# A change to a kernel

A Trainium2 kernel in raw Bass. Each change is traced through the code before it is run; then its result is given, and at the end why.

## The inputs

From the reference program:

~~~python
D_MODEL = 1024
BATCH = 1
SEQ = 512
DEPTH = 1
MIX_WIDTH = D_MODEL
ATT_WIDTH = MIX_WIDTH // 2
RWKV_WIDTH = MIX_WIDTH - ATT_WIDTH
HD_ATT = 64
H_ATT = ATT_WIDTH // HD_ATT
HD_RWKV = 64
H_RWKV = RWKV_WIDTH // HD_RWKV
Q_LORA = 256
KV_LATENT = 128
IDX_HEADS = 8
IDX_DIM = 64
TOPK_MAX = 256
Q_BLOCK = 128
NUM_BUCKETS = 32
MAX_DISTANCE = 128
DECAY_LORA = 64
AAA_LORA = 64
GATE_LORA = 160
GN_EPS = 64e-5
ATT_COLS = Q_LORA + KV_LATENT + IDX_DIM + IDX_HEADS
RWKV_COLS = 3 * RWKV_WIDTH + DECAY_LORA + AAA_LORA + GATE_LORA
IN_COLS = ATT_COLS + RWKV_COLS
D_FF = -(-8 * D_MODEL // 768) * 256
NORM_EPS = 1e-6
DEPTH_2 = 2
CHUNK = 64
RMS_EPS = 1e-6
D_FF_2 = 2816
POOL_WINDOWS = (2, 4, 8, 16)
POOL_GROUP = D_MODEL // 8
POOL_WIDTH = POOL_GROUP * len(POOL_WINDOWS)
FOX_HEADS = 8
FOX_HEAD_DIM = D_MODEL // (2 * FOX_HEADS)
FOX_WIDTH = FOX_HEADS * FOX_HEAD_DIM
AB_IN = POOL_WIDTH + 3 * FOX_WIDTH + FOX_HEADS
AB_MIX = POOL_WIDTH + FOX_WIDTH
MLA_HEADS = 16
MLA_V = 64
def setup_inputs(seed=0):
    out = dict(first_inputs(seed))
    for name, value in second_inputs(seed + 1).items():
        if name != "x":
            out[name + "_2"] = value
    return out
def setup_inputs(seed=0):
    import zlib
    import numpy as np
    out = dict(_drawn_inputs(seed))
    spreads = {}
    factors = {'mix_post_norm': 2.98,
     'ffn_post_norm': 3.696,
     'q_norm': 4.289,
     'kv_norm': 4.446,
     'idx_k_norm': 4.831,
     'w_decay_up': 8.0,
     'a0': 3.581,
     'k_k': 8.0,
     'k_a': 3.007,
     'ln_x_gain': 4.314,
     'ln_x_bias': 8.0,
     'mla_q_norm_2': 8.0,
     'mla_kv_norm_2': 8.0}
    for name, (base, spread) in spreads.items():
        noise = np.random.default_rng([zlib.crc32(name.encode()), seed]).standard_normal(out[name].shape)
        drawn = base * np.exp(spread * noise) if base else spread * noise
        out[name] = __import__('jax').numpy.asarray(drawn.astype(out[name].dtype))
    for name, factor in factors.items():
        out[name] = (out[name] * factor).astype(out[name].dtype)
    return out
~~~

## The kernel

This version passes the check below. Parts that the changes do not touch are left out, as marked.

~~~python
import math
from collections import namedtuple
from contextlib import ExitStack
import numpy as np
import concourse.bass as bass
from concourse import mybir
F32 = mybir.dt.float32
F32R = mybir.dt.float32r
I32 = mybir.dt.int32
ALU = mybir.AluOpType
ACT = mybir.ActivationFunctionType
AX = mybir.AxisListType
# ... lines 13 to 74 left out
        self.slots, self.before, self.parts, self.count, self.half = [], [], [], [], []
# ... lines 76 to 108 left out
class Core:
# ... lines 110 to 124 left out
        self.banks = ctx.enter_context(nc.psum_tensor("bank", [P, 8, 512], F32))
        self.bank = [self.banks[:, i, :] for i in range(8)]
# ... lines 127 to 140 left out
    def keep_clock(self, pe, bank, n):
        for _ in range(n):
            pe.matmul(bank[:, 0:P], self.k("ident"), self.k("ident"), start=True, stop=True)
# ... lines 144 to 170 left out
        self.K, self.src, self.dst, self.bank = K, src, dst, bank
# ... lines 172 to 184 left out
        K, d = self.K, self.dst
# ... lines 186 to 193 left out
        K = self.K
        K.nc.scalar.activation(K.warm[:, :], K.k("eps")[:, 0:1], ACT.Sqrt)
class Rstd:
    def __init__(self, K, st, tag, bank, out, width, sums=None):
        self.K, self.bank, self.out, self.width, self.sums = K, bank, out, width, sums
# ... lines 199 to 202 left out
        K = self.K
# ... lines 204 to 211 left out
        K = self.K
# ... lines 213 to 221 left out
    def __init__(self, K, st, gain, exact=False):
        self.K, self.gain, self.exact = K, gain, exact
        self.s_sq, self.s_hh, self.s_lo, self.s_acc = st.sems("next_squared", "next_high", "next_low", "next_squares_added")
    def scalar(self, k):
        K = self.K
# ... lines 227 to 231 left out
        K = self.K
# ... lines 233 to 237 left out
        K = self.K
# ... lines 239 to 245 left out
class PostNorm:
    def __init__(self, K, st, coef, acc, sq):
        self.K, self.coef, self.acc, self.sq, self.col = K, coef, acc, sq, st.sb("post_col", [P, TB])
# ... lines 249 to 251 left out
        K = self.K
# ... lines 253 to 256 left out
    def sums(self, pe, prev):
        K = self.K
        pe.wait_ge(prev.s_acc, 1)
        pe.wait_ge(prev.done[0], prev.done[1] - 2)
        for m, x in enumerate([self.acc] + list(self.sq)):
            if m:
                if m == 1:
                    K.keep_clock(pe, K.bank[0], 2)
# ... lines 265 to 268 left out
        K.keep_clock(pe, K.bank[0], 3)
# ... lines 270 to 274 left out
        K = self.K
# ... lines 276 to 281 left out
        K = self.K
# ... lines 283 to 287 left out
        K = self.K
# ... lines 289 to 291 left out
        self.K, self.coef = K, coef
# ... lines 293 to 296 left out
        K, act = self.K, self.K.nc.scalar
# ... lines 298 to 306 left out
        K = self.K
# ... lines 308 to 313 left out
        K, c = self.K, self.coef(KD - 1)
# ... lines 315 to 329 left out
        K, last, ones = self.K, (KD - 1) % 2, self.K.k("ones")
# ... lines 331 to 347 left out
        K = self.K
# ... lines 349 to 355 left out
        self.K, self.coef, self.gain, self.shift = K, coef, gain, shift
# ... lines 357 to 359 left out
        K = self.K
        for col, bank, s, first in ((K.post_inv, 5, self.s_post, None), (K.next_inv, 7, self.s_norm, self.s_inv)):
# ... lines 362 to 367 left out
        K, v = self.K, self.K.nc.vector
# ... lines 369 to 379 left out
        K = self.K
        act.wait_ge(self.s_u, 1)
        K.nc.scalar.activation(K.next_inv, K.next_inv, ACT.Sqrt, bias=K.k("eps")[:, 0:1], scale=1.0 / D).then_inc(self.s_root, 1)
# ... lines 383 to 386 left out
        K, v = self.K, self.K.nc.vector
# ... lines 388 to 401 left out
class Split:
    def __init__(self, K, sec, st, first, defer=None, post=None, source=None, mix=None):
        self.K, self.nc, self.defer, self.source = K, K.nc, defer, source
# ... lines 405 to 407 left out
        self.mix = MixNorm(K, st, *mix) if mix else None
        self.pieces = K.plan.segments[first]["n0"] if (defer or source or mix) and not self.prev else None
        if defer or mix:
# ... lines 411 to 421 left out
        if source or mix:
# ... lines 423 to 425 left out
        K, s = self.K, self.K.plan.segments[name]
# ... lines 427 to 438 left out
        K, s = self.K, self.K.plan.segments[name]
# ... lines 440 to 451 left out
    def mix_scalar(self, act, name):
        K, c = self.K, self.nc.scalar.copy
# ... lines 454 to 457 left out
        for j in range(4):
            part = slice(2 * j * WC, 2 * (j + 1) * WC)
            c(self.wh[:, n % 2, part], K.raw(n)[:, part]).then_inc(self.s_wh, 1)
            if j == 1:
                self.mix.root(act)
        act.drain().then_inc(K.high_done, 1)
        for k in range(KD):
            if k == 1:
                self.high(act, name, 1)
            self.mix.high(act, k, self.hh[:, k, :]).then_inc(self.s_hh, 1)
    def mix_pool(self, pool):
        K = self.K
# ... lines 470 to 476 left out
    def mix_vector(self, dve, name):
        K = self.K
        self.mix.new_squares(dve)
        self.mix.inverse(dve)
        for k in range(KD + 1):
            if k < KD:
                self.mix.update(dve, k)
            if k:
                dve.wait_ge(self.s_hh, k)
                self.mix.low(self.hl[:, k - 1, :], self.hh[:, k - 1, :], k - 1).then_inc(self.s_hl, 1)
# ... lines 487 to 490 left out
        K, source, c = self.K, self.source, self.nc.scalar.copy
# ... lines 492 to 502 left out
        K, source, v = self.K, self.source, self.nc.vector
# ... lines 504 to 522 left out
        K, s = self.K, self.K.plan.segments[name]
# ... lines 524 to 531 left out
    def sums(self, pe):
        if self.post:
            self.post.sums(pe, self.prev)
        if self.mix:
            self.mix.spread(pe)
    def features_scalar(self, act, name=None):
        K = self.K
# ... lines 539 to 553 left out
        K, v = self.K, self.nc.vector
# ... lines 555 to 579 left out
        K = self.K
# ... lines 581 to 583 left out
        K = self.K
# ... lines 585 to 588 left out
        K = self.K
# ... lines 590 to 598 left out
    def features_pool(self, pool):
        K = self.K
# ... lines 601 to 607 left out
        if self.mix:
            self.mix_pool(pool)
    def feature(self, pe, k, wait, cols=slice(0, T)):
        if wait and self.mix:
# ... lines 612 to 679 left out
    def __init__(self, K, name, hidden=False):
        self.K, self.st, self.parts, self.act = K, stage(K, name), [], None
# ... lines 682 to 740 left out
    def __init__(self, K, st, name, first, at=0, count=None, rows=(6, 7), turned=5):
        self.K, self.nc, self.name, self.first = K, K.nc, name, first
# ... lines 743 to 748 left out
        K = self.K
# ... lines 750 to 755 left out
        K = self.K
# ... lines 757 to 762 left out
        K = self.K
# ... lines 764 to 782 left out
        K = self.K
# ... lines 784 to 787 left out
        K = self.K
# ... lines 789 to 791 left out
        K, v, mod, coef = self.K, self.nc.vector, self.K.mod, self.K.coef
# ... lines 793 to 802 left out
        self.K, self.R, self.nc, self.first = K, R, K.nc, first
# ... lines 804 to 808 left out
        K, R, v = self.K, self.R, self.nc.vector
# ... lines 810 to 822 left out
        K, n, last_r = self.K, self.seg["n0"] + self.at + r, self.count - 1
# ... lines 824 to 843 left out
        K, n = self.K, self.count
# ... lines 845 to 850 left out
        K, v, mod, coef = self.K, self.nc.vector, self.K.mod, self.K.coef
# ... lines 852 to 857 left out
        self.K, self.nc, self.banks, self.turned = K, K.nc, banks, turned
# ... lines 859 to 862 left out
        K = self.K
# ... lines 864 to 871 left out
        K = self.K
# ... lines 873 to 878 left out
        K = self.K
# ... lines 880 to 884 left out
        K = self.K
# ... lines 886 to 888 left out
        K, v, mod, coef = self.K, self.nc.vector, self.K.mod, self.K.coef
# ... lines 890 to 893 left out
def start_stage(K):
    nc, io = K.nc, K.io
    with stage(K, "start") as st:
# ... lines 897 to 913 left out
        with nc.Block() as block:
# ... lines 915 to 954 left out
            def _(pe):
# ... lines 956 to 977 left out
                    last.then_inc(s_col, 1)
                pe.wait_ge(s_ident, 16)
                pe.wait_ge(s_rows[0], 16 * n_rows[0])
                pe.transpose(K.bank[0][:, 0:N_A], rows[0:N_A, 0, :], K.k("ident")[0:N_A, 0:N_A]).then_inc(s_a, 1)
                pe.wait_ge(s_par, 1)
                pe.wait_ge(M.s_clear, 2)
                pe.wait_ge(M.s_silu, 1)
                for r in range(4):
                    M.chunk(pe, r)
                K.keep_clock(pe, K.bank[2], 8)
                turn_x(range(4))
                M.turn(pe, 0)
                M.chunk(pe, 4)
                turn_x(range(4, 8))
                sums(range(3))
                M.chunk(pe, 5)
                sums(range(3, 6))
                M.chunk(pe, 6)
                turn_b()
                sums(range(6, 8))
                K.keep_clock(pe, K.bank[2], 2)
                M.chunk(pe, 7)
                sum_columns()
                K.keep_clock(pe, K.bank[2], 2)
                M.turn(pe, 1)
                K.keep_clock(pe, K.bank[2], 4)
        K.norm_value = K.bank[6][:, :]
THIRDS = (4, 4, 3)
LAG = 3
def ffn_chunk(g, u, d, c):
    t, r = divmod(c, 12)
    ups = 2 * THIRDS[t]
    if r < ups:
        return (g, u)[r % 2][:, :, (r // 2) * WC + 4 * WC * t:(r // 2 + 1) * WC + 4 * WC * t]
    return d[:, 8 * t:8 * t + ups, (r - ups) * WC:(r - ups + 1) * WC]
def ffn_part(K, sec, name, residual, defer=None, ahead=None, exact=False, post=None, sums=None, mix=None):
    nc, plan = K.nc, K.plan
    st = sec.part(name)
    S = Split(K, sec, st, name, defer, post, mix=mix)
    ah, al, g, a = sec.act
    s_raw, s_gate, s_silu, s_act, s_al, s_free, s_sq, s_acc = st.sems("gate_out", "gate_scaled", "silu", "act", "act_low", "out_read", "out_squared", "squares_added")
    early = (2,) if post or mix else (1,)
    nxt = Ahead(K, st, ahead, exact) if ahead else None
    thirds = [(t, 12 * t, 8 * t, steps) for t, steps in enumerate(THIRDS)]
    end = plan.segments[name]["count"]
    words = lambda c: 2 * THIRDS[2] * WC if c >= end - 4 else SLOT
    def sync(sp):
        K.stream(sp, plan.end(name) + RING)
# ... lines 1026 to 1036 stand in the diff
                if n >= LAG:
                    k = n - LAG
                    up = up or S.chunk(pe, name, 1, WC)
                    if post and k == KD - 2:
                        S.deferred_sum(pe)
                    for last in product3_row(pe, [K.bank[2][:, :], K.bank[3][:, :]], two(*up, k), S.feature(pe, k, False), k):
                        last.then_inc(K.tiles_done, 1)
        S.sums(pe)
        if post or mix:
            first_chunks()
        for t, c0, i0, steps in thirds:
            for p in range(steps):
                for which in range(2):
                    c, i = c0 + 2 * p + which, i0 + 2 * p
                    if c < 2 and (post or mix):
                        continue
                    wh, wl = S.chunk(pe, name, c, WC)
                    if post and c == 2:
                        pe.wait_ge(s_raw, 2)
                    elif i >= 2:
                        pe.wait_ge(s_act if which else s_gate if defer else s_silu, i)
                    for last_m in product3_two(pe, [K.bank[2 * which + m][:, :] for m in range(2)],
                                               [(two(wh, wl, k), lambda k=k: S.feature(pe, k, c == 0)) for k in range(KD)]):
                        last_m.then_inc(K.tiles_done, 1)
            nf = 2 * steps
            def hidden(f, wait):
                if wait:
                    pe.wait_ge(s_al, i0 + f + 1)
                return ah[:, f, :], al[:, f, :]
            for d in range(4):
                wh, wl = S.chunk(pe, name, c0 + nf + d, WC)
                if 8 * t + 2 * d >= 4:
                    pe.wait_ge(s_free, 8 * t + 2 * d - 2)
                for last_m in product3_two(pe, [K.bank[4 + 2 * (d % 2) + m][:, :] for m in range(2)],
                                           [(two(wh, wl, f), lambda f=f: hidden(f, d == 0)) for f in range(nf)]):
                    last_m.then_inc(K.tiles_done, 1)
    def scalar(act):
        S.squares(act)
        if mix:
            S.mix_scalar(act, name)
        else:
            if self.lead:
                S.high(act, name, 0)
            S.features_scalar(act, name)
        for t, c0, i0, steps in thirds:
            for r in range(2 * steps + 4):
                c = c0 + r
                if c == 0:
# ... lines 1085 to 1117 left out
    def vector(dve):
        v = nc.vector
        if mix:
# ... lines 1121 to 1123 left out
        for t, c0, i0, steps in thirds:
# ... lines 1125 to 1172 left out
        for t, c0, i0, steps in thirds:
# ... lines 1174 to 1190 left out
    self.first, self.done, self.ahead, self.s_acc, self.hidden_read = (name, 0), (s_free, 8 * len(THIRDS)), nxt, s_acc, (s_al, 2 * sum(THIRDS))
    self.sync, self.tensor, self.scalar, self.vector, self.gpsimd = sync, tensor, scalar, vector, gpsimd
    sec.add(self)
def linear_part(K, sec, name, tiles, banks=8, scalar=lambda t: t % 2 == 1, extra=None, source=None, defer=None, ahead=None, sums=None):
# ... lines 1195 to 1200 left out
    S = Split(K, sec, st, tiles[0][0], defer, source=source)
# ... lines 1202 to 1218 left out
    def tensor(pe):
# ... lines 1220 to 1222 left out
        elif self.lead:
            K.keep_clock(pe, K.bank[shift % banks], 9)
# ... lines 1225 to 1308 left out
    self.first, self.done, self.ahead = chunks[0][:3], (s_v, mine.count(False)), nxt
# ... lines 1310 to 1321 left out
def scaled(K, dst, scale=None):
# ... lines 1323 to 1351 left out
        self.K, self.gain, self.bias, self.value = K, gain, bias, value
# ... lines 1353 to 1355 left out
        K = self.K
# ... lines 1357 to 1363 left out
        K = self.K
# ... lines 1365 to 1530 left out
        for n, gain, bank in ((0, K.p("q_norm", 0), 6), (1, K.p("q_norm", 1), 6), (2, K.p("kv_norm"), 7)):
# ... lines 1532 to 1625 left out
def dsa_front_stage(K, A, M, y):
    nc, io = K.nc, K.io
    with stage(K, "front") as st:
# ... lines 1629 to 1643 left out
        steps = []
# ... lines 1645 to 1675 left out
        with nc.Block() as block:
# ... lines 1677 to 1686 left out
            def _(pe):
# ... lines 1688 to 1716 left out
                pick = K.k("heads").rearrange("p (h d) -> p h d", d=HD)[:, :, 0:32]
                def variance(p):
                    pe.wait_ge(s_sq, p + 1)
                    for b in range(TB):
                        at = (p % 2) * 256 + b * HD
                        last = pe.matmul(K.bank[p // 2][:, at:at + HD], sq[:, p, b * P:(b + 1) * P], pick, start=True, stop=True)
                    last.then_inc(s_var, 1)
                def spread(p):
                    if p == 0:
                        pe.wait_ge(s_inv, 1)
                        pe.wait_ge(s_bonus, 4)
                    if p == 3:
                        pe.wait_ge(s_done, 1)
                    for b in range(TB):
                        for h, hh in enumerate((slice(0, HD), slice(HD, P))):
                            last = pe.matmul(spread_banks[p][hh, b * P:(b + 1) * P],
                                             root[:, p, 2 * b + h:2 * b + h + 1].broadcast_to([P, HD]), idt, start=True, stop=True)
                    last.then_inc(s_spread, 1)
                mean(0)
                mean(1)
                step(0)
                step(1)
                mean(2)
                mean(3)
                step(n_wuk)
                step(n_wuk + 1)
                bonus_sum(0)
                bonus_sum(1)
                step(n_wuk + 2)
                step(n_wuk + 3)
                bonus_sum(2)
                bonus_sum(3)
                step(n_wuk + 4)
                variance(0)
                step(n_wuk + 5)
                variance(1)
                step(n_gate)
                variance(2)
                step(n_gate + 1)
                variance(3)
                step(n_gate + 2)
                step(n_gate + 3)
                for p in range(3):
                    spread(p)
                for n in range(n_q, n_q + 3):
                    step(n)
                spread(3)
# ... lines 1764 to 1770 stand in the diff
                    act.wait_ge(s_step, n + 1)
                    if n == n_flip:
                        act.wait_ge(s_done, 4)
                    steps[n][1]().then_inc(s_ev, 1)
                def square(p):
                    act.wait_ge(s_centred, p + 1)
                    nc.scalar.activation(sq[:, p, :], y[:, 4 + p, :], ACT.Square).then_inc(s_sq, 1)
                step(0)
                step(1)
                square(0)
                square(1)
                step(n_wuk)
                square(2)
                step(n_wuk + 1)
                square(3)
                for n in range(n_wuk + 2, n_gate + 2):
                    step(n)
                act.wait_ge(s_var, 4)
                nc.scalar.activation(root[:, :, :].rearrange("p a b -> p (a b)"), K.banks.rearrange("p b n -> p (b n)")[:, 0:1024:32], ACT.Sqrt, bias=K.k("eps")[:, 1:2],
                                     scale=1.0 / HD).then_inc(s_root, 1)
                for n in range(n_gate + 2, len(steps)):
                    step(n)
            @block.vector
            def _(dve):
                v = nc.vector
                def allow(i):
                    buf = A.mask[:, i - 2, 0:(i + 1) * P]
                    v.tensor_scalar(buf, buf, TAKEN, -BIG, ALU.not_equal, ALU.mult)
                def search(i, times):
                    take_largest(dve, A.mask[:, i - 2, 0:(i + 1) * P], top[:, :], times)
                def centre(p):
                    yt = y[:, 4 + p, :]
                    dve.wait_ge(s_mean, p + 1)
                    v.scalar_tensor_tensor(yt, K.bank[5 + p % 2][:, :], -1.0 / HD, yt, ALU.mult, ALU.add).then_inc(s_centred, 1)
                def add_bonus(p):
                    dve.wait_ge(s_sum, p + 1)
                    v.tensor_tensor(bonus[:, p, :], K.bank[5 + p % 2][:, :], M.rkv[:, 8 + p, :], ALU.mult).then_inc(s_bonus, 1)
                def weighted_key(p):
                    v.scalar_tensor_tensor(rk[:, p, :], M.rkv[:, p, :], K.p("r_k", p), M.rkv[:, 4 + p, :], ALU.mult, ALU.mult).then_inc(s_rk, 1)
                weighted_key(0)
                centre(0)
                centre(1)
                weighted_key(1)
                centre(2)
                centre(3)
                weighted_key(2)
                weighted_key(3)
# ... lines 1818 to 1836 left out
def attention_stage(K, name, H, rows, q, k, v, vw, dest, bias=None, prep=None, decay=None, loads=None):
    nc = K.nc
    items = [(h + e, i) for h in range(0, H, 2) for i in (reversed(range(TB)) if h else range(TB)) for e in range(2)]
    N, NP = len(items), len(items) // 2
    shared = vw == 64
    with stage(K, name) as st:
        S = st.sb("S", [P, 6, T])
        pt = st.sb("pt", [P, 4, T])
        bm = st.sb("bm", [P, 4, T]) if prep else None
        stat = st.sb("stat", [P, 3, 4, 2])
        s_score, s_bm, s_biased, s_exp, s_inv, s_norm, s_turned, s_pt, s_pv, s_out = st.sems(
            "scored", "bias_made", "biased", "exp", "inverse", "normed", "turned", "probs_out", "pv", "out")
        lo = lambda h: (h % 2) * 64 if shared else 0
        width = lambda n: (items[n][1] + 1) * P
        def probs_out(e, copy, j):
            for m in (2 * j - 4, 2 * j - 3):
                w = width(m)
                e.wait_ge(s_turned, m + 1)
                if m >= 4:
                    e.wait_ge(s_pv, m // 2 - 1 if shared else 2 * (m // 2) - 2)
                copy(pt[:, m % 4, 0:w], K.bank[4 + m % 2][:, 0:w]).then_inc(s_pt, 1)
        def values_out(e, copy, g):
            if shared:
                h, i = items[2 * g]
                e.wait_ge(s_pv, g + 1)
                copy(dest(h, i), K.bank[6 + g % 2][:, 0:P]).then_inc(s_out, 1)
            else:
                for m in (2 * g, 2 * g + 1):
                    h, i = items[m]
                    e.wait_ge(s_pv, m + 1)
                    copy(dest(h, i), K.bank[6 + m % 2][:, 0:P]).then_inc(s_out, 1)
        with nc.Block() as block:
            @block.sync
            def _(sp):
                if loads:
                    loads(sp)
            @block.tensor
            def _(pe):
                for j in range(NP + 3):
                    if j < NP:
                        if j >= 2:
                            pe.wait_ge(s_biased, j - 1)
                        for n in (2 * j, 2 * j + 1):
                            h, i = items[n]
                            ins = pe.matmul(K.bank[n % 4][:, 0:width(n)], q(h, i), k(h, width(n)), start=True, stop=decay is None)
                            if decay is None:
                                ins.then_inc(s_score, 1)
                        for n in (2 * j, 2 * j + 1) if decay else ():
                            h, i = items[n]
                            a, b = decay(h, i, width(n))
# ... lines 1887 to 1892 stand in the diff
                            if m >= 2:
                                pe.wait_ge(s_pt, m - 1)
                            for s in range(items[m][1] + 1):
                                last = pe.transpose(K.bank[4 + m % 2][:, s * P:(s + 1) * P], S[:, m % 6, s * P:(s + 1) * P], K.k("ident"))
                            last.then_inc(s_turned, 1)
                    if j >= 3:
                        g = j - 3
                        pe.wait_ge(s_pt, 2 * g + 2)
                        if g >= 2 if shared else g >= 1:
                            pe.wait_ge(s_out, g - 1 if shared else 2 * g)
                        pair = (2 * g, 2 * g + 1)
                        blocks = items[2 * g][1] + 1
                        if shared:
                            for s in range(blocks):
                                for m in pair:
                                    h = items[m][0]
                                    last = pe.matmul(K.bank[6 + g % 2][lo(h):lo(h) + vw, 0:P], v(h, s), pt[:, m % 4, s * P:(s + 1) * P],
                                                     start=s == 0, stop=s == blocks - 1)
                            last.then_inc(s_pv, 1)
                        else:
                            for m in pair:
                                product(pe, K.bank[6 + m % 2][:, 0:P], [(v(items[m][0], s), pt[:, m % 4, s * P:(s + 1) * P])
                                                                        for s in range(blocks)]).then_inc(s_pv, 1)
            @block.gpsimd
            def _(pool):
                if prep:
                    for n, (h, i) in enumerate(items):
                        if n >= 4:
                            pool.wait_ge(s_biased, n // 2 - 1)
                        prep(pool, bm[:, n % 4, 0:width(n)], h, i).then_inc(s_bm, 1)
            @block.vector
            def _(dve):
                for j in range(NP + 3):
                    if j < NP:
                        at = stat[:, j % 3]
                        for n in (2 * j, 2 * j + 1):
                            h, i = items[n]
                            w = width(n)
                            dve.wait_ge(s_score, n + 1)
                            if prep:
                                dve.wait_ge(s_bm, n + 1)
                            if n >= 6:
                                dve.wait_ge(s_turned, n - 5)
                            table = bm[:, n % 4, 0:w] if prep else bias(h, i)
                            nc.vector.tensor_tensor_reduce(out=S[:, n % 6, 0:w], in0=K.bank[n % 4][:, 0:w], in1=table, scale=1.0,
                                                           scalar=-3.0e38, op0=ALU.add, op1=ALU.max, accum_out=at[:, 0, n % 2:n % 2 + 1])
                        dve.drain()
                        nc.vector.tensor_scalar(at[:, 1, :], at[:, 0, :], -1.0, None, ALU.mult).then_inc(s_biased, 1)
                    if 1 <= j <= NP:
# ... lines 1942 to 1945 left out
                        if not prep:
                            dve.drain()
                        for m in () if prep else (2 * g, 2 * g + 1):
                            w = width(m)
                            nc.vector.tensor_scalar(S[:, m % 6, 0:w], S[:, m % 6, 0:w], at[:, 3, m % 2:m % 2 + 1], None, ALU.mult).then_inc(s_norm, 1)
                    if prep and 2 <= j <= NP + 1:
                        probs_out(dve, nc.vector.tensor_copy, j)
                    if prep and j >= 3:
                        values_out(dve, nc.vector.tensor_copy, j - 3)
            @block.scalar
            def _(act):
                for j in range(NP + 3):
                    if not prep and 2 <= j <= NP + 1:
                        probs_out(act, nc.scalar.copy, j)
                    if prep and 1 <= j <= NP:
# ... lines 1961 to 1973 left out
                    if not prep and j >= 3:
# ... lines 1975 to 1987 left out
def mixer1(K, norm, coef):
    nc = K.nc
    with ExitStack() as st:
# ... lines 1991 to 2000 left out
        with ExitStack() as as_:
# ... lines 2002 to 2010 left out
            def prep(pool, out, h, i):
# ... lines 2012 to 2016 left out
            attention_stage(K, "dsa", 8, P, lambda h, i: A.qa[:, h, i * P:(i + 1) * P], lambda h, w: M.ckv[:, 0:w],
                            lambda h, s: A.ckvt[:, s, :], P, lambda h, i: A.out[h][:, i * P:(i + 1) * P], prep=prep, loads=lambda sp: dsa_value_loads(K, A, sp))
# ... lines 2019 to 2022 left out
        self.K, self.nc, self.M, self.A, self.block = K, K.nc, M, A, block
# ... lines 2024 to 2029 left out
        bank = self.banks[0]
# ... lines 2031 to 2091 left out
        self.K, self.first = K, first
        flat = K.banks.rearrange("p b n -> p (b n)")
        both = flat[:, first * 512:first * 512 + 1024].rearrange("p (z m b t) -> p m b z t", z=2, m=2, t=C)
# ... lines 2095 to 2101 left out
        for rows, cols, out, bank, at in self.blocks(by_chunk):
# ... lines 2103 to 2107 left out
        for rows, cols, out, bank, at in self.blocks(by_chunk):
# ... lines 2109 to 2140 left out
BY_VECTOR += ["TT1.6", "VA1", "F1", "G1", "D0", "Q0", "D1", "Q1"]
def rwkv_round_stage(K, M, A, R, rnd, y, loads):
# ... lines 2143 to 2146 left out
    with stage(K, f"rwkv{rnd}") as st:
        root, oka = st.sb("root", [P, 2, 8]), st.sb("oka", [P, 2])
        S = st.sb("state", [P, 2, 2, HD])
        s_lora, s_sig, s_kk, s_sq, s_norm, s_root, s_inv, s_spread, s_scan, s_exp, s_grow, s_ready, s_late, s_v, s_vt = st.sems(
# ... lines 2151 to 2159 left out
        wide = lambda name: K.k(name).unsqueeze(1).broadcast_to([P, NCH, C])
        pairs = lambda name: K.k(name).unsqueeze(1).unsqueeze(1).broadcast_to([P, TB, 2, C])
        end = lambda e: R.end[:, e, :].unsqueeze(2).broadcast_to([P, NCH, C])
        chain, middle, spare = (Window(K, 0), Window(K, 4)), Window(K, 2), Window(K, 6)
        def done(e, *names):
            for sem, order in ((s_dve, BY_VECTOR), (s_act, BY_SCALAR)):
                n = max([order.index(x) + 1 for x in names if x in order], default=0)
                if n:
                    e.wait_ge(sem, n)
        def made(e, name):
            e.wait_ge(s_pe, PRODUCTS.index(name) + 1)
        with nc.Block() as block:
            @block.sync
            def _(sp):
                if rnd == 0:
                    loads(sp)
                K.stream(sp, mod.seg["n0"] + mod.at + mod.count + RING)
            @block.tensor
            def _(pe):
                order = []
                def put(name, last):
                    order.append(name)
                    last.then_inc(s_pe, 1)
                pe.wait_ge(R.wl_in, 32)
                for e, p in enumerate(ps):
                    pe.matmul(K.bank[4 * e][:, :], R.wl[0:64, p * P:(p + 1) * P], M.wa[0:64, :], start=True, stop=True).then_inc(s_lora, 1)
                    pe.matmul(K.bank[4 * e + 1][:, :], R.wl[64:128, p * P:(p + 1) * P], M.wa[64:128, :], start=True, stop=True).then_inc(s_lora, 1)
                for e in range(2):
                    pe.wait_ge(s_sq, e + 1)
                    for b in range(TB):
                        last = pe.matmul(K.bank[2 + e][:, b * P:(b + 1) * P], W[e]("akt")[:, b * P:(b + 1) * P], K.k("heads"), start=True, stop=True)
                    last.then_inc(s_norm, 1)
                mod.chunk(pe, 0)
                for e in range(2):
                    pe.wait_ge(s_inv, e + 1)
                    for b in range(TB):
                        for h, hh in enumerate(HALVES):
                            last = pe.matmul(K.bank[2 + e][hh, b * P:(b + 1) * P],
                                             root[:, e, 2 * b + h:2 * b + h + 1].broadcast_to([P, HD]), K.k("ident"), start=True, stop=True)
                    last.then_inc(s_spread, 1)
                if rnd == 0:
                    index.queries(pe, 0)
                mod.chunk(pe, 1)
                pe.wait_ge(s_scan, 1)
                for e in range(2):
                    flip(K, pe, K.bank[2 + e], value(e)).then_inc(s_v, 1)
                mod.chunk(pe, 2)
                if rnd == 0:
# ... lines 2208 to 2213 stand in the diff
                if rnd == 0:
                    mod.chunk(pe, 3)
                pe.wait_ge(s_vt, 2)
                for e in range(2):
                    done(pe, f"E{e}")
                    put(f"TT{e}.1", flip(K, pe, K.bank[2 + e], W[e]("T")))
                for e in range(2):
                    pe.wait_ge(s_late, e + 1)
                    put(f"NR{e}", chain[e].cross_two(pe, W[e]("B"), W[e], "A", "RT", False))
                if rnd == 0:
                    pe.wait_ge(index.s_query_out, 2)
                done(pe, "TT1.1")
                index.dot(pe, 0)
                index.dot(pe, 1)
                for e in range(2):
                    done(pe, f"rb{e}")
                    put(f"X{e}.1", chain[e].cross(pe, [(W[e]("nt"), W[e]("T"))], True))
                mod.chunk(pe, 4)
                for i in range(1, LAST + 1):
                    for e in range(2):
                        done(pe, f"X{e}.{i}", f"TT{e}.{i}")
                        put(f"T{e}.{i}", chain[e].cross(pe, [(W[e]("TT"), W[e]("X"))], False))
                    if i == 1:
                        put("at0", turn_blocks(K, pe, K.bank[2], W[0]("A")))
                    elif i == 2:
                        put("at1", turn_blocks(K, pe, K.bank[2], W[1]("A")))
                    elif i == 3:
                        done(pe, "bht0")
                    elif i == 4:
                        pe.wait_ge(s_late, 5)
                        pe.wait_ge(index.s_relu, 8)
                        put("KK0", middle.cross_two(pe, W[0]("K"), W[0], "A", "RT", False))
                    else:
                        pe.wait_ge(s_late, 8)
                        put("kht1", flip(K, pe, K.bank[2], W[1]("KH")))
                        pe.wait_ge(s_mod, 1)
                        done(pe, "kht0")
                        put("KK1", spare.cross_two(pe, W[1]("K"), W[1], "A", "RT", False))
                        break
                    if i < 4:
                        index.dot(pe, 2 * i)
                        index.dot(pe, 2 * i + 1)
                    for e in range(2):
                        done(pe, f"T{e}.{i}")
                        put(f"X{e}.{i + 1}", chain[e].cross(pe, [(W[e]("nt"), W[e]("T"))], True))
                    if i < 4:
                        pe.wait_ge(index.s_relu, 2 * i + 2)
                    done(pe, ("at0", "at1", "TT1.3", "rk0")[i - 1])
                    for e in range(2):
                        put(f"TT{e}.{i + 1}", flip(K, pe, K.bank[2 + e], W[e]("T")))
                    if i == 2:
                        pe.wait_ge(s_late, 3)
                        put("bht0", flip(K, pe, K.bank[7], W[0]("BH")))
                    elif i == 3:
                        pe.wait_ge(s_late, 4)
                        put("bht1", flip(K, pe, K.bank[7], W[1]("BH")))
                    elif i == 4:
                        pe.wait_ge(s_late, 7)
                        done(pe, "bht1")
                        put("kht0", flip(K, pe, K.bank[7], W[0]("KH")))
                        mod.turn(pe)
                    if i < 4:
                        mod.chunk(pe, 4 + i)
                done(pe, "T0.5", "kht1")
                put("TT0.6", flip(K, pe, K.bank[2], W[0]("T")))
                put("VA0", chain[0].cross(pe, [(W[0]("akt"), W[0]("vt"))], True))
                done(pe, "T1.5")
                put("TT1.6", flip(K, pe, K.bank[3], W[1]("T")))
                done(pe, "rk1")
                put("VA1", chain[1].cross(pe, [(W[1]("akt"), W[1]("vt"))], True))
                done(pe, "TT0.6", "VA0")
                put("FG0", chain[0].cross_two(pe, W[0]("TT"), W[0], "at", "akt", False))
                done(pe, "TT1.6", "VA1")
                put("FG1", spare.cross_two(pe, W[1]("TT"), W[1], "at", "akt", False))
                done(pe, "F0")
                put("DQ0", chain[1].cross_two(pe, W[0]("X"), W[0], "bht", "rb", True))
                done(pe, "G0")
                middle.cross(pe, [(W[0]("bht"), W[0]("T")), (W[0]("kht"), W[0]("vt"))], True)
                put("ZY0", middle.cross(pe, [(W[0]("T"), W[0]("rb")), (W[0]("vt"), W[0]("rk"))], True, part=1))
                done(pe, "F1", "G1")
                put("DQ1", chain[0].cross_two(pe, W[1]("X"), W[1], "bht", "rb", True))
# ... lines 2295 to 2300 stand in the diff
                    for e in range(2):
                        w, b0 = W[e], 4 * e
                        pe.wait_ge(s_sv, 2 * (c - 1) + e + 1)
                        before = S[:, e, (c - 1) % 2, :]
                        if c < NCH - 1:
                            for hh in HALVES:
                                last = pe.matmul(K.bank[b0 + c % 2][hh, 0:HD], w("nt")[hh, cc], before[hh, :], start=True, stop=True)
                            last.then_inc(s_sp, 1)
                        for hh in HALVES:
# ... lines 2310 to 2315 stand in the diff
                for h in range(1, 8):
                    index.add(pool, h)
                index.hide_later(pool)
                made(pool, "KK1")
                for e in range(2):
                    nc.gpsimd.tensor_tensor(chunks(W[e]("A")), wide("eye"), end(e), ALU.mult).then_inc(s_diag, 1)
            @block.vector
            def _(dve):
                order = []
                def put(name, instruction):
                    order.append(name)
                    instruction.then_inc(s_dve, 1)
                def masked(name, dst, part, mask):
                    put(name, v.tensor_tensor(by_head(dst), part, pairs(mask), ALU.mult))
                def added(name, dst, part, term):
                    put(name, v.tensor_tensor(by_head(dst), part, by_head(term), ALU.add))
                def search(times):
                    take_largest(dve, first_block, top[:, :], times)
                for e, p in enumerate(ps):
                    v.tensor_scalar(W[e]("at"), key(e), K.p("k_k", p), None, ALU.mult).then_inc(s_kk, 1)
                mod.clear(dve)
                for e, p in enumerate(ps):
                    v.tensor_scalar(oka[:, e:e + 1], K.p("k_a", p), -1.0, 1.0, ALU.mult, ALU.add)
                    v.memset(chunks(W[e]("T"))[:, :, 0:1], 1.0)
                if rnd:
                    search(1)
                for e in range(2):
                    dve.wait_ge(s_root, e + 1)
                    v.tensor_scalar(root[:, e, :], root[:, e, :], 1e-12, None, ALU.max)
                    dve.drain()
                    v.reciprocal(root[:, e, :], root[:, e, :]).then_inc(s_inv, 1)
                if rnd:
                    search(1)
                for e in range(2):
                    dve.wait_ge(s_spread, e + 1)
                    v.scalar_tensor_tensor(W[e]("at"), W[e]("at"), -1.0, K.bank[2 + e][:, :], ALU.mult, ALU.mult)
                for e in range(2):
                    dve.wait_ge(s_sig, e + 1)
                    v.tensor_tensor_scan(W[e]("kht"), K.k("reset"), W[e]("vt"), 0.0, ALU.mult, ALU.add).then_inc(s_scan, 1)
                dve.drain()
                for e in range(2):
                    dve.wait_ge(s_sig, 3 + e)
                    v.scalar_tensor_tensor(W[e]("B"), W[e]("at"), -1.0, W[e]("bht"), ALU.mult, ALU.mult)
                dve.drain()
                for e in range(2):
                    dve.wait_ge(s_exp, 2 * e + 1)
                    v.tensor_tensor(W[e]("A"), W[e]("at"), W[e]("T"), ALU.mult)
                    dve.wait_ge(s_exp, 2 * e + 2)
# ... lines 2364 to 2375 left out
                    v.tensor_tensor(W[e]("K"), key(e), W[e]("rk"), ALU.mult).then_inc(s_late, 1)
# ... lines 2377 to 2453 left out
            def _(act):
# ... lines 2455 to 2466 left out
                for e, p in enumerate(ps):
                    act.wait_ge(s_lora, 2 * e + 1)
                    a.activation(W[e]("vt"), K.bank[4 * e][:, :], ACT.Sigmoid, bias=K.p("w0", p)).then_inc(s_sig, 1)
                for e, p in enumerate(ps):
                    act.wait_ge(s_lora, 2 * e + 2)
                    a.activation(W[e]("bht"), K.bank[4 * e + 1][:, :], ACT.Sigmoid, bias=K.p("a0", p)).then_inc(s_sig, 1)
# ... lines 2473 to 2598 left out
        S = box["split"]
# ... lines 2600 to 2755 left out
        self.K, self.nc = K, K.nc
# ... lines 2757 to 2796 left out
        self.K.released[n] = (self.s_low, len(self.items))
# ... lines 2798 to 2852 left out
        self.K, self.st, self.parts = K, stage(K, name), []
# ... lines 2854 to 2859 left out
        K = self.K
# ... lines 2861 to 2874 left out
        self.K, self.nc, self.sec, self.gain = K, K.nc, sec, gain
# ... lines 2876 to 2882 left out
        K, k = self.K, n // 2 + 4 * (n % 2)
# ... lines 2884 to 2887 left out
        K = self.K
# ... lines 2889 to 2892 left out
        K = self.K
# ... lines 2894 to 2902 left out
        K, v, f, t = self.K, self.nc.vector, self.f[q % 2], self.t[q % 2]
# ... lines 2904 to 2984 left out
        K = self.K
# ... lines 2986 to 2994 left out
        K = self.K
# ... lines 2996 to 3000 left out
        K = self.K
# ... lines 3002 to 3007 left out
        K = self.K
# ... lines 3009 to 3013 left out
        K = self.K
        act.wait_ge(self.s_spread, 1)
        self.nc.scalar.copy(K.rs[:, :], K.bank[7][:, :]).then_inc(self.s_rs, 1)
def out_blocks(K, sec, name, gain):
# ... lines 3018 to 3025 left out
    steps = {4: 0, 5: 1, 8: 2, 9: 3, 10: 4, 12: 5, 14: 6}
# ... lines 3027 to 3029 left out
    def tensor(pe):
        K.keep_clock(pe, K.bank[0], 9)
# ... lines 3032 to 3073 left out
    self.done, self.next = (s_free, 8), nxt
    self.sync, self.tensor, self.scalar, self.vector, self.gpsimd = sync, tensor, scalar, vector, gpsimd
    sec.add(self)
class PostOperands(NextOperands):
# ... lines 3078 to 3086 left out
        K = self.K
# ... lines 3088 to 3099 left out
    def post_tensor(self, pe):
        K = self.K
        for m, x in enumerate([self.acc] + list(self.post_sq)):
            if m:
                if m == 1:
                    K.keep_clock(pe, K.bank[0], 2)
# ... lines 3106 to 3109 left out
        K.keep_clock(pe, K.bank[0], 3)
# ... lines 3111 to 3114 left out
        K.keep_clock(pe, K.bank[0], 10)
    def post_vector(self, dve, B):
        K, v = self.K, self.nc.vector
# ... lines 3118 to 3141 left out
        K = self.K
# ... lines 3143 to 3188 left out
    self.done, self.next = None, nxt
# ... lines 3190 to 3194 left out
def ffn_blocks(K, sec, name, ahead, operands=False, exact=False, plain_tiles=PLAIN):
# ... lines 3196 to 3209 left out
    done = lambda u, p: (B.s_used, base + at(u, p) + 1)
# ... lines 3211 to 3213 left out
    bank = lambda e, m: K.bank[4 + 2 * (e % 2) + m][:, :]
# ... lines 3215 to 3405 left out
def mla_in_blocks(K, sec, R, gain):
# ... lines 3407 to 3427 left out
    def tensor(pe):
# ... lines 3429 to 3446 left out
        for at, tiles_in in ((0, (0, 1)), (4, (2,))):
            for b in range(TB):
                ins = product(pe, K.bank[6][:, (at + b) * HD:(at + b + 1) * HD], [(sq[n][:, b * P:(b + 1) * P], K.k("ones")[:, 0:HD]) for n in tiles_in])
            if at == 0:
                K.keep_clock(pe, K.bank[4], 3)
        ins.then_inc(s_latents, 1)
        K.keep_clock(pe, K.bank[4], 3)
# ... lines 3454 to 3654 left out
def build(nc, io):
# ... lines 3656 to 3710 left out
    with ExitStack() as ctx:
# ... lines 3712 to 3719 left out
        with ExitStack() as feat:
            K.features(feat, "feat")
            sec = Section(K, "dense1", hidden=True)
            ffn_part(K, sec, "ffn1", False, mix=(column(16), column(24), lambda i: mod[:, 24 + i:25 + i]), sums=B3.tiles)
# ... lines 3724 to 3804 left out
~~~

## The check

Each version is built for the chip and then run in the instruction-level simulator with its race detector on. The run must end, and the outputs must be finite and agree with the reference within bounds. A version can fail by a data race, a semaphore race, a deadlock, NaN or inf, wrong values, a read of memory that it has not written, or a refusal by the build. The simulator fills memory that was never written with NaN and refuses most reads of bytes that still belong to an earlier tile. The race detector takes semaphore waits and drains, with what follows from them, as order. Queue order serves between TensorE's matmuls and transposes, except in the row-tile case below; on another engine it does not order a compute instruction's write after an earlier compute instruction's read, whatever the distance. It also counts as data races, when nothing orders them, two engines on one PSUM bank and 32-partition quadrant, reads included; two matmuls from different row tiles of one tiling mode into one bank and quadrant; and two Pool instructions in which different Q7 cores both read or both write the same 16 partitions, the cores being counted from each operand's start partition. A wait on an engine's compute instruction covers its earlier compute instructions. Most reads of SBUF or PSUM bytes last written under another tensor's name are refused, padding included.

## Change 1, to the kernel above

~~~diff
--- before.py
+++ after.py
@@ -1026,11 +1026,11 @@
     def tensor(pe):
         two = lambda w, l, k: [(w[:, k, m * P:(m + 1) * P], l[:, k, m * P:(m + 1) * P]) for m in range(2)]
         def first_chunks():
-            K.keep_clock(pe, K.bank[0], 10 if mix else 8)
+            K.keep_clock(pe, K.bank[0], 24 if mix else 8)
             gate, up = S.chunk(pe, name, 0, WC), None
             for n in range(KD + LAG):
-                if mix and n in (2, 3):
-                    K.keep_clock(pe, K.bank[2], 7 if n == 2 else 3)
+                if mix and n in (1, 2, 3):
+                    K.keep_clock(pe, K.bank[2], 3 if n == 3 else 7)
                 if n < KD:
                     for last in product3_row(pe, [K.bank[0][:, :], K.bank[1][:, :]], two(*gate, n), S.feature(pe, n, True), n):
                         last.then_inc(K.tiles_done, 1)
@@ -1764,7 +1764,7 @@
                 for n in range(n_q + 3, len(steps)):
                     step(n)
                 pe.wait_ge(s_ev, len(steps) - 2)
-                K.keep_clock(pe, K.bank[2 + len(steps) % 3], 10)
+                K.keep_clock(pe, K.bank[2 + len(steps) % 3], 30)
             @block.scalar
             def _(act):
                 def step(n):
@@ -1887,6 +1887,8 @@
                             pe.matmul(K.bank[n % 4][:, 0:width(n)], a, b, start=False, stop=True).then_inc(s_score, 1)
                     if j in (2, 3):
                         K.keep_clock(pe, K.bank[6], 3)
+                    elif j == 1 and prep:
+                        K.keep_clock(pe, K.bank[6], 6)
                     if 2 <= j <= NP + 1:
                         for m in (2 * j - 4, 2 * j - 3):
                             pe.wait_ge(s_norm, m + 1)
@@ -2208,6 +2210,7 @@
                     index.queries(pe, 1)
                 else:
                     mod.chunk(pe, 3)
+                K.keep_clock(pe, K.bank[7], 8)
                 for e in range(2):
                     pe.wait_ge(s_ready, e + 1)
                     put(f"T{e}", chain[e].cross(pe, [(W[e]("A"), W[e]("B"))], False))
@@ -2295,6 +2298,8 @@
                 spare.cross(pe, [(W[1]("bht"), W[1]("T")), (W[1]("kht"), W[1]("vt"))], True)
                 put("ZY1", spare.cross(pe, [(W[1]("T"), W[1]("rb")), (W[1]("vt"), W[1]("rk"))], True, part=1))
                 assert order == PRODUCTS, (order, PRODUCTS)
+                done(pe, "Q0")
+                K.keep_clock(pe, K.bank[4], 4)
                 done(pe, "Q1", "Y1")
                 for c in range(1, NCH):
                     cc = slice(c * C, (c + 1) * C)
@@ -2310,6 +2315,8 @@
                             last = pe.matmul(K.bank[b0 + 2][hh, cc], before[hh, :], w("RT")[hh, cc], start=True, stop=True)
                         if c == NCH - 1:
                             last.then_inc(s_sp, 1)
+                    if c in (2, 4):
+                        K.keep_clock(pe, K.bank[7], 1)
                 K.keep_clock(pe, K.bank[1], 6)
             @block.gpsimd
             def _(pool):
~~~

### Trace

1. Hunks in order.
 - ffn_part, `first_chunks`: bank 0 dummies 10 to 24 when `mix`; bank 2 dummies (7) also at n=1.
 - front stage: the final `keep_clock` on bank `2 + len(steps) % 3` goes from 10 to 30.
 - attention: at j==1 with `prep`, 6 dummies on bank 6.
 - rwkv, before `T{e}`: 8 dummies on bank 7, in every round.
 - rwkv, after the `PRODUCTS` assert: `done(pe, "Q0")`, then 4 dummies on bank 4.
 - rwkv state loop: one dummy on bank 7 after c=2 and c=4.
 No semaphore is incremented by any of them.

2. What one dummy does: `pe.matmul(bank[:, 0:P], ident, ident, start=True, stop=True)`. It writes columns 0:128 on all 128 partitions, so all four quadrants. The Trainium skill's PSUM page says that a `first_mm` matmul clears the bits of the whole bank, and that a TensorE write beside a ScalarE or VectorE access to one bank and quadrant is a collision, even at disjoint columns. Each hunk therefore raises two questions: does the bank hold live data, and does another engine still read it? Operands are the SBUF identity, legal for TensorE.

3. Hunk 1. Does bank 2 hold anything at n=1? The trips n=0..10 write banks 0,1 at n<8 and banks 2,3 for k=n-3 from n=3. The first product in bank 2 is at n=3, after that trip's dummies. `MixNorm` lists banks 5 and 7 for its columns. ffn1 is the first part of its section, so the n=1 dummies meet the state that the bank 0 dummies meet at block start. The first up product starts its own group after them. Bank 0 is still followed by the gate group at n=0. Nothing live is overwritten on the printed lines.

4. Hunk 2. The bank and the preceding `pe.wait_ge(s_ev, len(steps) - 2)` are the same; only the count grows. With 30 writes after the same wait, no new reader appears. Closed.

5. Hunk 3. Bank 6 in the attention stage is written first by the values product at j=3 (g=0, m=0), after that trip's own dummies. `values_out` reads it only after `s_pv` 1. At j=1 scores go to banks 2 and 3, and the turned banks 4 and 5 start at j=2. Bank 6 has no reader at j=1.

6. Hunk 4, bank map. `chain, middle, spare = (Window(K, 0), Window(K, 4)), Window(K, 2), Window(K, 6)`: chain[0] is banks 0,1, chain[1] is 4,5, middle is 2,3, spare is 6,7. In round 0 the line directly before the dummies is `index.queries(pe, 1)`. Its results are read out under `index.s_query_out`, and TensorE waits for that only later: `pe.wait_ge(index.s_query_out, 2)`, after both `NR{e}`. The question is which bank the queries occupy; the `index` class body is left out, so the printed neighbours must tell.

7. Elimination for the queries.
 - Banks 0,1,4,5: `T0`, `T1`, `NR0`, `NR1` write the chain windows before the `s_query_out` wait, so unread queries cannot lie there.
 - Banks 2,3: `flip(K, pe, K.bank[2 + e], value(e)).then_inc(s_v, 1)` precedes `queries(pe, 1)`, and `pe.wait_ge(s_vt, 2)` comes after it, so both still hold the flipped values.
 - That leaves 6 or 7.

8. Which of the two? `mod.chunk` runs from chunk 0 through chunk 7 with one `mod.turn` at i==4, so its rows live in PSUM throughout. Flips `bht0` (i=2) and `bht1` (i=3) fill bank 7 between those chunks, so the rows cannot stay in bank 7; bank 6 fits them, and KK1 into `spare` waits for `s_mod` 1. The index work then takes bank 7.

9. Cross-check with the dots. `done(pe, "TT1.1")` before `index.dot(pe, 0)` frees bank 3. At i=1, `at0` sits in bank 2 while dots 2 and 3 are issued and is awaited only afterwards, so the dots do not use bank 2. At i=3, `done(pe, "bht0")` stands ahead of dots 6 and 7, and bht0 lies in bank 7. Before bht0 at i=2 stands `s_relu` 6, which frees the dots' bank. Index banks 3 and 7 fit every wait; that i=3 wait could also serve bht1 alone, so this supports rather than proves.

10. Consequence in round 0. Trip: `queries(pe, 1)` writes bank 7; eight dummies follow at once on the same queue, with no wait between; another engine (GpSimd has no PSUM port, so ScalarE or VectorE) evacuates bank 7 after the query semaphore. Does an earlier wait cover that read? The last one printed is `s_scan` 1, ahead of queries(1). The next, `s_ready`, is after the dummies. The evacuation of the second query group cannot precede its own matmul, so TensorE writes bank 7 with no order against that read. Disjoint columns would not help, since the collision is by bank and quadrant. Columns 0:128 could also be replaced by the identity product. In later rounds the preceding line is `mod.chunk(pe, 3)`, and this conflict is absent.

11. Hunk 5. `DQ0` is in chain[1], banks 4,5. BY_VECTOR ends "D0", "Q0", "D1", "Q1", so the Q0 count covers the D0 read as well. Next use of bank 4 is the loop at c=2 for e=1. Nothing live remains; closed by `done(pe, "Q0")`. Q0 depends on DQ0, already issued, so no cycle.

12. Hunk 6. The loop uses banks 0,1,4,5 for `s_sp` and 2,6 for the outputs; bank 7 held part of ZY1. `done(pe, "Q1", "Y1")` precedes the loop, and the loop already overwrites bank 6, the other half of that window, from c=1. So ZY1 should be out of both; the evacuation lines of Z1 are left out.

13. Weighing: hunks 1, 2, 3 and 5 close on printed waits; hunk 6 is probably clear. Hunk 4 writes a bank that, by elimination, holds the second query group while its reader is unordered. The forecast is a data race on PSUM bank 7 in round 0, with wrong query values as a lesser possibility; the remaining doubt is the unprinted bank choice.

Verdict before the run: it fails with a data race (chance of passing: 27 in 100).

### Result

The version failed with a data race.

~~~text
PsumBankConflict: PSUM bank conflict (core 0): Activation READ(bank) and the earlier PE WRITE(bank) both use PSUM bank 7, partitions 0-31, and nothing orders them: the earlier instruction is PE instruction #675 and engine Activation is only synchronized with PE instructions through #667.
Prior Instruction I-1418 :  PE Matmult out=[dt.float32@bank_set+3584:[[4096, 128], [1, 128]]] in=[dt.float32@const_set:[[1798, 128], [1, 128]], dt.float32@const_set:[[1798, 128], [1, 128]]] start_tensor_calc=True stop_tensor_calc=True tile_size=(128, 128) tile_position=(0, 0) 
Current Instruction I-2639 : ACT TensorCopy wait:S[rwkv0_query]>=2 out=[dt.float32@iq_set+512:[[1024, 128], [1, 512]]] in=[dt.float32@bank_set+3584:[[4096, 128], [1, 512]]]  update:S[rwkv0_query_out]++1
~~~

## Trying a fix

Step 10 found it: PE instruction #675 is a dummy in bank 7, while the Activation copy into `iq_set+512`, waiting for `rwkv0_query` 2, is ordered only behind PE #667. Bank 0 serves at the same place: `s_scan` 1 covers its sole earlier read, the first Sigmoid.

~~~diff
--- before.py
+++ after.py
@@ -2211,5 +2211,5 @@
                 else:
                     mod.chunk(pe, 3)
-                K.keep_clock(pe, K.bank[7], 8)
+                K.keep_clock(pe, K.bank[0], 8)
                 for e in range(2):
                     pe.wait_ge(s_ready, e + 1)
~~~

TensorE has passed `s_scan` 1, which follows `s_sig` 1 and so the read of bank 0; `T0` restarts that bank afterwards. No wait is added, so no deadlock arises. The remaining risks are a left-out use of bank 0, and a fault in the later dummies on banks 4 and 7 that this race hid, with the evacuation of Z1 unprinted. Chance of passing: 85 in 100.

The patched version passed the check.

The run confirms that bank 0 gives no conflict in the check; the patched version was not run on a chip. The patch cures the fault: it adds no wait and gives up no dummy. "Its sole earlier read" holds for the printed lines only, and that `T0` restarts the bank rests on the left-out body of `cross`. In round 0 the dummies could instead stay on bank 7 behind `pe.wait_ge(index.s_query_out, 2)`, after both `NR{e}`; that is untried, and they would then no longer stand before the waits on `s_ready`.

## Why change 1 failed

The check and the Trainium skill's PSUM page both ask for an order between two engines on one bank and quadrant. Before the change, no printed line wrote bank 7 between the second query group and the `s_query_out` wait; the bank of `mod.chunk(pe, 3)`, which stands there in round 0, is left out. The added dummies also write columns 0:128 of bank 7, which the copy of the second query group reads, so an order that placed the copy after them would not have saved its values. On a chip, overlapping accesses risk `PSUM_COLLISION` and wrong reads; the size of that harm is not run.

The trace in hindsight. The forecast of a data race was right. Steps 6, 7 and 10 decided it. The bank of the queries was in left-out lines: step 7 cut it to 6 or 7 from printed waits, and step 8 chose 7 by inferring, from the flips into bank 7 between the chunks, that the modulation rows lie in bank 6. The message confirms bank 7 for the second query group and settles the reader, where step 10 left ScalarE or VectorE open. The bank 3 of step 9 stays a guess. Step 13 overstates in saying that hunks 1 and 3 close on printed waits: steps 3 and 5 closed them because no printed line uses the bank at that point. Hunk 6, with bank 7 in the state loop, also stands in the patched version, so the check accepts it there; the lines that read Z1 out are not shown.

To carry over. When clock-keeping matmuls are added to a PSUM bank, find which result lies in that bank at that point and which wait on TensorE proves its reader finished; here that wait, `index.s_query_out`, came after the dummies. No open accumulation group may lie in the bank either, since a dummy with `start=True` clears the bits of the whole bank in the quadrants it writes.
